# A change to a kernel

A Trainium2 kernel in raw Bass. Each change is traced through the code before it is run; then its result is given, and at the end why.

## The inputs

From the reference program:

~~~python
D_MODEL = 2048
BATCH = 1
SEQ = 256
DEPTH = 1
DEC_BATCH = 8
DEC_SEQ = 8
PAST_LEN = 2048
PAGE_SIZE = 128
HEAD_DIM = 128
FOX_HEADS = 8
FOX_WIDTH = FOX_HEADS * HEAD_DIM
NSA_HEADS = 8
NSA_KV_GROUPS = 2
HEADS_PER_GROUP = NSA_HEADS // NSA_KV_GROUPS
NSA_WIDTH = NSA_HEADS * HEAD_DIM
KV_WIDTH = NSA_KV_GROUPS * HEAD_DIM
N_NSA_BRANCHES = 3
N_MIXERS = 2
CMP_BLOCK = 32
CMP_STRIDE = 16
SEL_BLOCK = 64
N_SELECT = 16
N_LOCAL_SEL = 2
WINDOW = 512
N_GROUPS = 4
EXPERTS_PER_GROUP = 8
N_EXPERTS = N_GROUPS * EXPERTS_PER_GROUP
TOP_K_IN_GROUP = 2
D_FF_EXPERT = 256
ROPE_THETA = 10000.0
NORM_EPS = 1e-6
Q_BLOCK = 128
SEL_Q_BLOCK = 32
POOL_NUM = 5
POOL_DEN = 4
NEG_INF = -1e30
FORCE_SCORE = 1e9
IN_SIZES = (FOX_WIDTH, FOX_WIDTH, FOX_WIDTH, FOX_HEADS, NSA_WIDTH, KV_WIDTH, KV_WIDTH, KV_WIDTH, KV_WIDTH, KV_WIDTH, KV_WIDTH, NSA_HEADS * N_NSA_BRANCHES, N_MIXERS * D_MODEL)
IN_COLS = sum(IN_SIZES)
kernel_name = 'fox_nsa_gated_hybrid_hier_moe_step'
F32 = jnp.float32
~~~

The reference program's inputs, by name, type and shape:

~~~text
x_prompt: float32 [1, 256, 2048]
x_sample: float32 [8, 8, 2048]
cache_fox_k: float32 [1, 160, 128, 8, 128]
cache_fox_v: float32 [1, 160, 128, 8, 128]
cache_fox_logf: float32 [1, 160, 128, 8]
cache_cmp_k: float32 [1, 160, 128, 2, 128]
cache_cmp_v: float32 [1, 160, 128, 2, 128]
cache_slc_k: float32 [1, 160, 128, 2, 128]
cache_slc_v: float32 [1, 160, 128, 2, 128]
cache_win_k: float32 [1, 8, 512, 2, 128]
cache_win_v: float32 [1, 8, 512, 2, 128]
page_table: int32 [8, 16]
norm_mix: float32 [1, 2048]
w_in: float32 [1, 2048, 9760]
fox_f_bias: float32 [1, 8]
fox_q_norm: float32 [1, 128]
fox_k_norm: float32 [1, 128]
nsa_q_norm: float32 [1, 128]
nsa_k_norm: float32 [1, 128]
cmp_pos_k: float32 [1, 32, 128]
cmp_w1_k: float32 [1, 4096, 128]
cmp_w2_k: float32 [1, 128, 128]
cmp_pos_v: float32 [1, 32, 128]
cmp_w1_v: float32 [1, 4096, 128]
cmp_w2_v: float32 [1, 128, 128]
nsa_gate_bias: float32 [1, 24]
w_up_fox: float32 [1, 1024, 2048]
w_up_nsa: float32 [1, 1024, 2048]
w_out: float32 [1, 2048, 2048]
norm_ffn: float32 [1, 2048]
w_router_group: float32 [1, 2048, 4]
b_router_group: float32 [1, 4]
w_router_expert: float32 [1, 2048, 32]
b_router_expert: float32 [1, 32]
w_gate_e: float32 [1, 32, 2048, 256]
w_up_e: float32 [1, 32, 2048, 256]
w_down_e: float32 [1, 32, 256, 2048]
~~~

## The kernel

This version passes the check below. Parts that the changes do not touch are left out, as marked.

~~~python
from contextlib import ExitStack
import numpy as np
import concourse.bass as bass
from concourse import mybir
FP32 = mybir.dt.float32
I32 = mybir.dt.int32
ALU = mybir.AluOpType
ACT = mybir.ActivationFunctionType
AX = mybir.AxisListType
P = 128
DM = 2048
KD = DM // P
TP, NB, NT = 256, 8, 8
TS = NB * NT
T = TP + TS
# ... lines 16 to 24 left out
NE, NG, EPG, FF = 32, 4, 8, 256
# ... lines 26 to 53 left out
class Chain:
    def __init__(self, eng, sem):
        self.eng, self.sem, self.n = eng, sem, 0
    def __call__(self, ins):
        ins.then_inc(self.sem, 1)
        self.n = self.n + 1
        self.eng.wait_ge(self.sem, self.n)
# ... lines 61 to 64 left out
class Pieces:
    def __init__(self, region):
        self.region, self.at = region, 0
    def __call__(self, *shape):
        n = int(np.prod(shape[1:]))
        assert self.at + n <= self.region.shape[1], "the region is full"
        ap = self.region[0:shape[0], self.at:self.at + n]
        self.at += n
        if len(shape) == 3:
            return ap.rearrange("p (a b) -> p a b", a=shape[1])
        if len(shape) == 4:
            return ap.rearrange("p (a b c) -> p a b c", a=shape[1], b=shape[2])
        return ap
class Mem:
    def __init__(self, nc, ctx, mixer):
        def keep(name, *shape, dt=FP32):
            return ctx.enter_context(nc.sbuf_tensor(name, list(shape), dt))
        def sb(name, *shape, dt=FP32):
            return mixer.enter_context(nc.sbuf_tensor(name, list(shape), dt))
        def sem(name):
            return ctx.enter_context(nc.semaphore(name))
# ... lines 86 to 90 left out
        self.wring = sb("wring", P, SLOTS, DM)
        self.zt = sb("zt", P, NQK, T)
        self.vt = sb("vt", P, 3, NV, P)
        self.ut = sb("ut", P, KD, T)
        self.onsa = sb("onsa", P, H, T)
        self.gb = sb("gb", P, H * 3, TS)
        self.gtok = sb("gtok", P, 2, H * 3)
        self.small = sb("small", 64, T)
        self.snew_all = sb("snew", P, 3 * H * TS)
# ... lines 100 to 104 left out
        self.selmask_all = sb("selmask", P, PAGES * P)
        self.blockof = self.selmask_all[0:NSB, :]
        self.ncum = sb("ncum", P, NB, PAGES, FH)
        self.posc = sb("posc", P, 2)
# ... lines 109 to 113 left out
        self.utf = self.ut[:, :, :].rearrange("p k t -> p (k t)")
        self.tail = a[:, 2 * KD * T:KVS * 1024]
        self.h01 = a[:, KD * T:KD * T + 2 * DM].rearrange("p (b n) -> p b n", b=2)
        self.h2 = a[:, KD * T + 2 * DM:2 * KD * T].rearrange("p (q n) -> p q n", q=2)
# ... lines 118 to 120 left out
        self.pages = sb("pages", 1, NB * PAGES, dt=I32)
# ... lines 122 to 134 left out
def compress_stage(nc, m, a):
    with ExitStack() as ctx:
        def sem(name):
            return ctx.enter_context(nc.semaphore(name))
        rows = [x[:, 0:8192].rearrange("p (q v g i j) -> p q v g i j", q=PAGES, v=2, g=G, i=CSTR)
                for x in (m.flat, m.zt[:, :, :].rearrange("p j t -> p (j t)"))]
        room = Pieces(m.selmask_all)
# ... lines 142 to 144 left out
        hid_ready, out_done, out_kept = sem("hid_ready"), sem("out_done"), sem("out_kept")
# ... lines 146 to 149 left out
        def _(sp):
# ... lines 151 to 170 left out
        def _(pe):
# ... lines 172 to 193 left out
            def second(i, s, kv):
                first = isinstance(i, int)
                pe.wait_ge(hid_ready, i * 4 + (2 * s + kv + 1))
# ... lines 197 to 223 left out
        def _(act):
            def gelu(i, s, kv):
                act.wait_ge(sum_ready, i * 4 + (2 * s + kv + 1))
                nc.scalar.activation(hid[:, kv, :], pre[:, kv, :], ACT.Gelu_apprx_tanh,
                                     bias=m.posc[:, kv:kv + 1]).then_inc(hid_ready, 1)
# ... lines 229 to 240 left out
        def _(dve):
# ... lines 242 to 268 left out
def project_stage(nc, m, a):
    with ExitStack() as ctx:
        def sem(name):
            return ctx.enter_context(nc.semaphore(name))
# ... lines 273 to 276 left out
        one, two, three = Pieces(m.flat[:, KD * T + KD * 64 + 2 * T:8192]), Pieces(m.selmask_all), Pieces(m.snew_all)
# ... lines 278 to 289 left out
        base = list(m.w_uses)
        m.w_uses = [x + NW // SLOTS for x in base]
        block = ctx.enter_context(nc.Block())
        @block.sync
        def _(sp):
# ... lines 295 to 321 left out
            sp.dma_start(a["u_t"], m.ut[:, :, :]).then_inc(u_out, 16)
# ... lines 323 to 325 left out
        def _(pool):
# ... lines 327 to 332 left out
        def _(pe):
# ... lines 334 to 339 left out
            for k in range(KD):
                last = nc.tensor.matmul(m.bank[0:64, 1, 0:T], wsmall[:, k, :], m.ut[:, k, :],
                                        start=(k == 0), stop=(k == KD - 1))
            last.then_inc(small_done, 1)
            def product(n, s):
                pe.wait_ge(m.w_in[s], n * 4 - 4 * s + 16 * (base[s] + 1) if not isinstance(n, int)
                           else 16 * (base[s] + n // SLOTS + 1))
                if not (isinstance(n, int) and n < 2):
                    pe.wait_ge(z_kept, n - 1)
                for k in range(KD):
                    last = nc.tensor.matmul(m.bank[:, 2 + s % 2, 0:T], m.wring[:, s, k * P:(k + 1) * P], m.ut[:, k, :],
# ... lines 351 to 405 left out
        def _(act):
# ... lines 407 to 410 left out
            nc.scalar.activation(rs[:, :], m.bank[:, 0, 0:T], ACT.Sqrt, bias=m.eps[:, :], scale=1.0 / DM
# ... lines 412 to 450 left out
        def _(dve):
# ... lines 452 to 455 left out
            for k in range(KD):
                nc.vector.scalar_tensor_tensor(out=m.ut[:, k, :], in0=xt[:, k, :], scalar=m.p("norm_mix")[:, k:k + 1],
# ... lines 458 to 496 left out
def prompt_stage(nc, m, a):
    with ExitStack() as ctx:
        def sem(name):
            return ctx.enter_context(nc.semaphore(name))
        low, mid_ = Pieces(m.flat[:, 0:8192]), Pieces(m.utf)
# ... lines 502 to 526 left out
        idx = ctx.enter_context(nc.sbuf_tensor("idx", [P, 1], I32))
# ... lines 528 to 543 left out
        def _(sp):
# ... lines 545 to 550 left out
        def _(pool):
            pool.dma_start(idx[:, :], a["pages_col"]).then_inc(idx_in, 16)
            pool.wait_ge(idx_in, 16)
            pool.indirect_dma_start(out=arow[:, :], out_offset=None, in_=a["logf_pool"],
                                    in_offset=bass.IndirectOffsetOnAxis(ap=idx[:, :], axis=0)).then_inc(lf_in, 16)
        @block.tensor
        def _(pe):
# ... lines 558 to 685 left out
        def _(act):
# ... lines 687 to 726 left out
        def _(dve):
# ... lines 728 to 766 left out
            step(nc.vector.tensor_tensor(pair[:, 1, :], pair[:, 1, :], c("before"), ALU.mult))
# ... lines 768 to 833 left out
def decode_stage(nc, m, a):
    with ExitStack() as ctx:
        def sem(name):
            return ctx.enter_context(nc.semaphore(name))
        ring = [x.rearrange("p (q n) -> p q n", q=4) for x in
                (m.flat[:, 0:4 * PW], m.flat[:, 4 * PW:8 * PW], m.wflat[:, 0:4 * PW], m.utf[:, 0:4 * PW])]
        in_arena, in_wring = Pieces(m.flat[:, 8 * PW:KVS * 1024]), Pieces(m.wflat[:, 4 * PW:7168])
        in_vt = Pieces(m.vt[:, 0:2, :, :].rearrange("p a h d -> p (a h d)"))
# ... lines 842 to 860 left out
        def _(sp):
# ... lines 862 to 890 left out
        def _(pe):
# ... lines 892 to 1019 left out
        def _(act):
# ... lines 1021 to 1042 left out
        def _(dve):
# ... lines 1044 to 1112 left out
def merge_stage(nc, m, a):
    with ExitStack() as ctx:
        pieces = Pieces(m.tail)
        def sem(name):
            return ctx.enter_context(nc.semaphore(name))
# ... lines 1118 to 1127 left out
        base = list(m.w_uses)
        m.w_uses = [x + NW // SLOTS for x in base]
        block = ctx.enter_context(nc.Block())
        @block.sync
        def _(sp):
            sp.dma_start(m.ut[:, :, :], a["u_t"]).then_inc(u_in, 16)
# ... lines 1134 to 1142 left out
        def _(pe):
            def arrived(n, s):
                pe.wait_ge(m.w_in[s], 16 * (base[s] + 1) + 4 * (n - s))
            def column(j, jj):
# ... lines 1147 to 1149 left out
                for t in range(3):
                    s = (3 * jj + t) % SLOTS
                    arrived(j * 3 + t, s)
                    for k in range(KD):
                        w = m.wring[:, s, k * P:(k + 1) * P]
                        if t < 2:
                            last = nc.tensor.matmul(m.bank[:, bk + t, 0:T], w, m.ut[:, k, :], start=(k == 0),
# ... lines 1157 to 1189 left out
        def _(act):
            def gates(j, jj):
                for t in range(2):
                    act.wait_ge(tile_done, j * 3 + t + 1)
                    if t == 0 and not (isinstance(j, int) and j < 2):
                        act.wait_ge(mix_ready, j - 1)
                    nc.scalar.activation(sg[:, jj % 2, t, :], m.bank[:, 4 * (jj % 2) + t, 0:T], ACT.Sigmoid
                                         ).then_inc(sig_ready, 1)
            for j in range(4):
                gates(j, j)
            with act.Fori(1, KD // 4) as i:
                for jj in range(4):
                    gates(i * 4 + jj, jj)
            for half in range(2):
                for b in range(2):
                    act.wait_ge(h_ready, 5 * half + 2 * b + 2)
                    nc.scalar.activation(junk.rearrange("p (c n) -> p c n", c=2),
                                         h01[:, b, :].rearrange("p (c q n) -> p c q n", c=2, q=2)[:, :, half, :], ACT.Square,
                                         accum_out=m.ss[:, b, half:half + 1]).then_inc(ss_ready, 1)
                    act.wait_ge(ss_ready, 3 * half + b + 1)
                act.wait_ge(h_ready, 5 * half + 5)
                nc.scalar.activation(junk[:, 0:512], h2[:, half, :], ACT.Square,
                                     accum_out=m.ss[:, 2, half:half + 1]).then_inc(ss_ready, 1)
                act.wait_ge(ss_ready, 3 * half + 3)
        @block.vector
        def _(dve):
            with dve.Fori(0, KD // 4) as i:
                for jj in range(4):
                    j = i * 4 + jj
                    bk = 4 * (jj % 2)
                    dve.wait_ge(sig_ready, j * 2 + 2)
                    dve.wait_ge(tile_done, j * 3 + 3)
                    nc.vector.tensor_tensor(pa[:, :], m.bank[:, bk + 2, 0:T], sg[:, jj % 2, 0, :], ALU.mult)
                    nc.vector.tensor_tensor(pb[:, :], m.bank[:, bk + 3, 0:T], sg[:, jj % 2, 1, :], ALU.mult
                                            ).then_inc(dve_step, 1)
                    dve.wait_ge(dve_step, j + 1)
                    nc.vector.tensor_tensor(mix[:, bass.ds(j, 1), :].rearrange("p o t -> p (o t)"), pa[:, :], pb[:, :],
                                            ALU.add).then_inc(mix_ready, 1)
                    dve.wait_ge(mix_ready, j + 1)
            dve.wait_ge(x_in, 16)
            for half in range(2):
                dve.wait_ge(tile_done, 3 * KD + 8 * half + 8)
                for b in range(2):
                    for c in range(2):
                        hv = h01[:, b, c * 1024 + half * 512:c * 1024 + (half + 1) * 512]
                        nc.vector.tensor_tensor(hv, hv, m.bank[:, OB[half][2 * b + c], :], ALU.add).then_inc(h_ready, 1)
                hv = h2[:, half, :]
                nc.vector.tensor_tensor(hv, hv, m.bank[:, OB[half][4], :], ALU.add).then_inc(h_ready, 1)
TW = 32
NOV = 9
NX = 20
NTILE = NE + NX
NY = 10
SLOTS_E = NTILE * TW
NGRP = NTILE // 4
GU = KD * 2 * FF
DN = 2 * DM
E_LAYOUT = [("fold", P), ("tri2", P), ("stack", TW), ("slot0", NE), ("past", NE), ("upto", NE * NE), ("over", NOV),
            ("before", EPG * EPG), ("nth", NX), ("row", 1), ("half", 1)]
E_AT = {}
_at = 0
for _name, _n in E_LAYOUT:
    E_AT[_name] = (_at, _n)
# ... lines 1253 to 1275 stand in the diff
        self.hi_at, self.lo_at = sb("hi_at", P, 3, dt=I32), sb("lo_at", P, 3, dt=I32)
        self.hi2_at, self.lo2_at = sb("hi2_at", P, 1, dt=I32), sb("lo2_at", P, 1, dt=I32)
        self.w_hi, self.w_lo = sb("w_hi", P, 3), sb("w_lo", P, 3)
        self.w_at = sb("w_at", P, NX, dt=I32)
        self.tok_at = sb("tok_at", P, NGRP, dt=I32)
        self.un = m.flat[:, 0:KD * T]
        self.xg = m.flat[:, 0:DM]
        self.ut_x = m.flat[:, DM:2 * DM].rearrange("p (k t) -> p k t", k=KD)
        self.part = m.flat[:, 2 * DM:2 * DM + 512]
        self.yt = [m.flat[:, KD * T + 512 * s:KD * T + 512 * s + 512] for s in range(NY)]
# ... lines 1286 to 1299 stand in the diff
    with ExitStack() as ctx:
        pieces = Pieces(m.tail)
        def sem(name):
# ... lines 1303 to 1310 stand in the diff
        ge, gsel, gp, gs = pieces(P, 3, NG), pieces(P, 3, NG), pieces(P, 3), pieces(P, 3)
        et, ev, ew, es = pieces(P, 3, NG, EPG), pieces(P, 3, EPG), pieces(P, 3, EPG), pieces(P, 3)
        esel = pieces(P, 3, EPG)
        q1, q2 = pieces(P, 3, EPG, EPG), pieces(P, 3, EPG, EPG)
        comb, chosen = pieces(P, 3, NG, EPG), pieces(P, 3, NG, EPG)
        c9, o9, upto, end, base = more(P, NE, NOV), pieces(P, NE), pieces(P, NE, NE), pieces(P, NE), pieces(P, NE)
        ov, at1, val, top = pieces(P, 3, NE), pieces(P, 3, NE), pieces(P, 3, NE), pieces(P, 3, NE)
        hi, both, lo = pieces(P, 3), pieces(P, 3), pieces(P, 3)
        nxt, nth = more(P, NX, NE), pieces(P, NX)
        def c(name, rows=P):
            at, n = E_AT[name]
            return ec[0:rows, at:at + n]
        r_in, un_ready, un_out, fold_done, rs_ready = (
            sem("r_in"), sem("un_ready"), sem("un_out"), sem("fold_done"), sem("rs_ready"))
        tr_done, kept_a, kept_d, wr_ready = sem("tr_done"), sem("kept_a"), sem("kept_d"), sem("wr_ready")
        lg_done, lgt_ready, lt_done = sem("lg_done"), sem("lgt_ready"), sem("lt_done")
        dve_step, to_exp, exp_done = sem("dve_step"), sem("to_exp"), sem("exp_done")
        chosen_ready, rank_done, slots_ready, put, table_in = (
            sem("chosen_ready"), sem("rank_done"), sem("slots_ready"), sem("put"), sem("table_in"))
        NTR = 10
        block = ctx.enter_context(nc.Block())
        @block.sync
        def _(sp):
            sp.dma_start(wr[:, :, :], a["w_router"].rearrange("p (k c) -> p k c", k=KD)).then_inc(r_in, 16)
            sp.dma_start(br[:, :], a["b_router"].broadcast_to([P, NG + NE])).then_inc(r_in, 16)
            sp.dma_start(ec[:, :], a["e_consts"]).then_inc(r_in, 16)
# ... lines 1337 to 1344 stand in the diff
            pool.wait_ge(slots_ready, 1)
            for b in range(3):
                rows = P if b < 2 else TS
                for idx in (e.hi_at, e.lo_at):
                    pool.indirect_dma_start(out=a["slot_token"],
                                            out_offset=bass.IndirectOffsetOnAxis(ap=idx[0:rows, b:b + 1], axis=0),
                                            in_=e.token_id[0:rows, b:b + 1], in_offset=None).then_inc(put, 16)
            pool.wait_ge(put, 96)
            pool.dma_start(e.tok_at[:, :], a["slot_token"].rearrange("(g p) o -> p (g o)", p=P),
                           allow_slow_non_contiguous=True).then_inc(table_in, 16)
            pool.wait_ge(table_in, 16)
        @block.scalar
        def _(act):
            act.wait_ge(rs_ready, 1)
            nc.scalar.activation(rs, rs, ACT.Sqrt, bias=m.eps[:, :], scale=1.0 / DM).then_inc(rs_ready, 1)
            act.dma_start(a["h_kept"], m.flat[:, KD * T:2 * KD * T]).then_inc(un_out, 16)
            act.wait_ge(un_ready, 2)
            for b in range(2):
                act.dma_start(a["u_tok"][b * P:(b + 1) * P, :], un01[:, b, :]).then_inc(un_out, 16)
            act.wait_ge(un_ready, 3)
            for cc in range(2):
                act.dma_start(a["u_tok"][TP:T, cc * 1024:cc * 1024 + 1024],
                              un2[64 * cc:64 * cc + 64, :, :].rearrange("p q n -> p (q n)")).then_inc(un_out, 16)
            for n in range(0, NTR, 2):
                act.wait_ge(tr_done, n + 1)
                b, kg = n // 4, n % 4
                if n < 8:
                    nc.scalar.activation(ut[:, 4 * kg:4 * kg + 4, b * P:(b + 1) * P],
                                         m.bank[:, 1 + n % 4, :].rearrange("p (k t) -> p k t", k=4), ACT.Copy
                                         ).then_inc(kept_a, 1)
                else:
                    q = n - 8
                    for cc in range(2):
                        last = nc.scalar.activation(ut[:, 8 * cc + 4 * q:8 * cc + 4 * q + 4, TP:T], m.bank[
                            :, 1 + n % 4, :].rearrange("p (k c t) -> p k c t", k=4, c=2)[:, :, cc, :], ACT.Copy)
                    last.then_inc(kept_a, 1)
            act.wait_ge(lg_done, 1)
            nc.scalar.activation(lgt[:, 0:T], m.bank[0:NG + NE, 5, 0:T], ACT.Copy)
            nc.scalar.activation(lgt[:, T:3 * P], m.bank[0:NG + NE, 5, TP:T], ACT.Copy).then_inc(lgt_ready, 1)
            act.wait_ge(to_exp, 1)
            nc.scalar.activation(ge[:, :, :], ge[:, :, :], ACT.Exp).then_inc(exp_done, 1)
            act.wait_ge(to_exp, 2)
            nc.scalar.activation(ev[:, :, :], ev[:, :, :], ACT.Exp).then_inc(exp_done, 1)
            act.wait_ge(un_out, 80)
        @block.tensor
        def _(pe):
            pe.wait_ge(r_in, 64)
            pe.wait_ge(dve_step, 1)
            nc.tensor.matmul(m.bank[:, 0, 0:1], c("fold"), rs[:, 2:3], start=True, stop=True).then_inc(fold_done, 1)
            for n in range(NTR):
                pe.wait_ge(un_ready, min(n // 4 + 1, 3))
                if n >= 4:
                    pe.wait_ge((kept_a, kept_d)[n % 2], (n - 4) // 2 + 1)
                for j in range(4):
                    src = un01[:, n // 4, (n % 4 * 4 + j) * P:(n % 4 * 4 + j + 1) * P] if n < 8 else \
                        un2[:, n - 8, j * P:(j + 1) * P]
                    last = nc.tensor.transpose(m.bank[:, 1 + n % 4, j * P:(j + 1) * P], src, m.c("ident"))
                last.then_inc(tr_done, 1)
            pe.wait_ge(kept_a, 5)
            pe.wait_ge(kept_d, 5)
            pe.wait_ge(wr_ready, 1)
            for k in range(KD):
                last = nc.tensor.matmul(m.bank[0:NG + NE, 5, 0:T], wr[:, k, :], ut[:, k, :],
# ... lines 1408 to 1410 left out
            for b in range(3):
                last = nc.tensor.transpose(m.bank[:, 6, b * 36:(b + 1) * 36], lgt[:, b * P:(b + 1) * P],
                                           m.c("ident")[0:NG + NE, 0:NG + NE])
# ... lines 1414 to 1416 left out
            rank = m.bank[:, 7, 0:3 * NE].rearrange("p (b e) -> p b e", b=3)
# ... lines 1418 to 1420 left out
            for out, lhs2 in ((rank[:, 2, :], c("tri2", TS)), (m.bank[:, 7, 3 * NE:4 * NE], m.c("ones", TS))):
# ... lines 1422 to 1426 left out
        def _(dve):
# ... lines 1428 to 1440 left out
            nc.vector.tensor_tensor(wr[:, :, :], wr[:, :, :], bc(m.p("norm_ffn"), NG + NE), ALU.mult
                                    ).then_inc(wr_ready, 1)
            for n in range(1, NTR, 2):
                dve.wait_ge(tr_done, n + 1)
                b, kg = n // 4, n % 4
                if n < 8:
                    nc.vector.tensor_copy(ut[:, 4 * kg:4 * kg + 4, b * P:(b + 1) * P],
                                          m.bank[:, 1 + n % 4, :].rearrange("p (k t) -> p k t", k=4)
                                          ).then_inc(kept_d, 1)
                else:
                    q = n - 8
                    for cc in range(2):
                        last = nc.vector.tensor_copy(ut[:, 8 * cc + 4 * q:8 * cc + 4 * q + 4, TP:T], m.bank[
# ... lines 1454 to 1484 left out
                last = nc.vector.tensor_reduce(ev[:, t, :], et[:, t, :, :].rearrange("p g e -> p e g"), AX.X, ALU.add)
            step(last)
            step(nc.vector.tensor_reduce(es[:, :], ev[:, :, :], AX.X, ALU.max))
            nc.vector.tensor_tensor(ev[:, :, :], ev[:, :, :], bc(es[:, :], EPG), ALU.subtract).then_inc(to_exp, 1)
            dve.wait_ge(exp_done, 1)
            step(nc.vector.tensor_reduce(gp[:, :], ge[:, :, :], AX.X, ALU.add))
            step(nc.vector.reciprocal(gp[:, :], gp[:, :]))
            dve.wait_ge(exp_done, 2)
            step(nc.vector.tensor_reduce(es[:, :], ev[:, :, :], AX.X, ALU.add))
            step(nc.vector.reciprocal(es[:, :], es[:, :]))
            step(nc.vector.tensor_tensor(ev[:, :, :], ev[:, :, :], bc(es[:, :], EPG), ALU.mult))
            ranks(ev, ew, EPG)
            step(nc.vector.tensor_scalar(esel[:, :, :], ew[:, :, :], 2.0, None, ALU.is_lt))
            for t in range(3):
                last = nc.vector.tensor_tensor(chosen[:, t, :, :], bc(gsel[:, t, :], EPG), mid(esel[:, t, :], NG),
                                               ALU.mult)
            last.then_inc(chosen_ready, 1)
            step(nc.vector.tensor_tensor(ew[:, :, :], esel[:, :, :], ev[:, :, :], ALU.mult))
            step(nc.vector.tensor_reduce(es[:, :], ew[:, :, :], AX.X, ALU.add))
            step(nc.vector.reciprocal(es[:, :], es[:, :]))
            step(nc.vector.tensor_tensor(es[:, :], es[:, :], gp[:, :], ALU.mult))
            step(nc.vector.tensor_tensor(ew[:, :, :], ew[:, :, :], bc(es[:, :], EPG), ALU.mult))
            for t in range(3):
                last = nc.vector.tensor_tensor(comb[:, t, :, :], bc(gsel[:, t, :], EPG), mid(ew[:, t, :], NG), ALU.mult)
            step(last)
            dve.wait_ge(rank_done, 1)
            count = m.bank[:, 7, 3 * NE:4 * NE]
            rank = m.bank[:, 7, 0:3 * NE].rearrange("p (b e) -> p b e", b=3)
            nc.vector.tensor_scalar(ov[:, :, :], rank, TW + 0.5, None, ALU.is_gt)
            nc.vector.tensor_tensor(at1[:, :, :], rank, mid(c("slot0"), 3), ALU.add)
            step(nc.vector.tensor_tensor(c9[:, :, :], bc(count, NOV), mid(c("over"), NE), ALU.is_ge))
            step(nc.vector.tensor_reduce(o9, c9[:, :, :], AX.X, ALU.add))
            step(nc.vector.tensor_tensor(upto[:, :, :], mid(o9, NE), c("upto").rearrange("p (j i) -> p j i", i=NE),
                                         ALU.mult))
            step(nc.vector.tensor_reduce(end, upto[:, :, :], AX.X, ALU.add))
            step(nc.vector.tensor_tensor(base, end, o9, ALU.subtract))
            step(nc.vector.scalar_tensor_tensor(out=base, in0=base, scalar=float(TW), in1=c("past"), op0=ALU.mult,
                                                op1=ALU.add))
            step(nc.vector.tensor_tensor(ov[:, :, :], ov[:, :, :], mid(base, 3), ALU.mult))
            step(nc.vector.tensor_tensor(at1[:, :, :], at1[:, :, :], ov[:, :, :], ALU.add))
            ch = chosen.rearrange("p b g e -> p b (g e)")
            cm = comb.rearrange("p b g e -> p b (g e)")
            step(nc.vector.tensor_tensor(val[:, :, :], at1[:, :, :], ch, ALU.mult))
            nc.vector.tensor_reduce(both, val[:, :, :], AX.X, ALU.add)
            step(nc.vector.tensor_reduce(hi, val[:, :, :], AX.X, ALU.max))
            nc.vector.tensor_tensor(top[:, :, :], val[:, :, :], bc(hi, NE), ALU.is_equal)
            step(nc.vector.tensor_tensor(lo, both, hi, ALU.subtract))
            nc.vector.tensor_scalar(e.hi_at[:, :], hi, -1.0, None, ALU.add)
            nc.vector.tensor_scalar(e.lo_at[:, :], lo, -1.0, None, ALU.add).then_inc(slots_ready, 1)
            nc.vector.scalar_tensor_tensor(out=e.hi2_at[:, :], in0=hi[:, 2:3], scalar=2.0, in1=c("half"), op0=ALU.mult,
                                           op1=ALU.add)
            nc.vector.scalar_tensor_tensor(out=e.lo2_at[:, :], in0=lo[:, 2:3], scalar=2.0, in1=c("half"), op0=ALU.mult,
                                           op1=ALU.add)
            step(nc.vector.tensor_tensor(top[:, :, :], top[:, :, :], cm, ALU.mult))
            nc.vector.tensor_reduce(e.w_hi[:, :], top[:, :, :], AX.X, ALU.add)
            step(nc.vector.tensor_tensor(val[:, :, :], cm, top[:, :, :], ALU.subtract))
            nc.vector.tensor_reduce(e.w_lo[:, :], val[:, :, :], AX.X, ALU.add)
            step(nc.vector.tensor_tensor(nxt[:, :, :], mid(end, NX), bc(c("nth"), NE), ALU.is_lt))
            step(nc.vector.tensor_reduce(nth, nxt[:, :, :], AX.X, ALU.add))
            step(nc.vector.tensor_scalar(e.w_at[:, :], nth, float(P), c("row"), ALU.mult, ALU.add))
def experts_stage(nc, m, e, a):
    with ExitStack() as ctx:
        def sem(name):
# ... lines 1548 to 1558 stand in the diff
        hb = back[:, 5 * DM:5 * DM + KD * T]
        hb01 = hb[:, 0:2 * DM].rearrange("p (b n) -> p b n", b=2)
        h_in = sem("h_in")
# ... lines 1562 to 1585 stand in the diff
            sp.wait_ge(m.stores, 7 * 16)
        @block.gpsimd
        def _(pool):
            def gather(n):
                g = GROUPS[n]
                if n:
                    pool.wait_ge(xt_done, 4 * n)
                pool.indirect_dma_start(out=e.xg, out_offset=None, in_=a["u_tok"],
# ... lines 1594 to 1609 stand in the diff
            gather(0)
            load_gu(0)
            n = 1
            for i, (kind, x) in enumerate(ORDER):
                while n < NGRP and FIRST_USE[GROUPS[n - 1]] <= i + 1:
                    gather(n)
                    n += 1
                if kind == "more":
                    if x + 1 < NX:
                        load_gu(x + 1)
                    load_dn(x)
            for s in range(NY):
                pool.wait_ge(y_free[s], 16 * ((NTILE - s + NY - 1) // NY))
            pool.wait_ge(dn_done, NTILE)
            for b in range(3):
                for j in range(2):
                    idx = (e.hi_at, e.lo_at)[j][:, b:b + 1] if b < 2 else (e.hi2_at, e.lo2_at)[j][:, :]
                    src = a["y_slot"] if b < 2 else a["y_slot"].rearrange("r (c n) -> (r c) n", c=2)
                    pool.indirect_dma_start(out=got[b][j], out_offset=None, in_=src,
                                            in_offset=bass.IndirectOffsetOnAxis(ap=idx, axis=0)).then_inc(back_in, 16)
        @block.tensor
        def _(pe):
            pe.wait_ge(e.small_in, 16)
            def turn(n):
                g = GROUPS[n]
                pe.wait_ge(xg_in, 16 * n + 16)
                for kg in range(4):
                    if n or kg >= 2:
                        pe.wait_ge(ut_ready, 4 * n + kg - 1)
                    for j in range(4):
                        k = 4 * kg + j
                        last = nc.tensor.transpose(m.bank[:, 2 + kg % 2, j * P:(j + 1) * P], e.xg[:, k * P:(k + 1) * P],
                                                   m.c("ident"))
                    last.then_inc(xt_done, 1)
            def first(i):
# ... lines 1645 to 1668 stand in the diff
                    pe.wait_ge(hid_ready, i - 1)
                for f in range(4):
                    last = nc.tensor.matmul(m.bank[:, 4 + i % 2, f * TW:(f + 1) * TW], e.part[:, f * P:(f + 1) * P],
                                            e.stack[:, :], start=True, stop=True)
                last.then_inc(st_done, 1)
# ... lines 1674 to 1685 stand in the diff
                    for j in range(4):
                        cols = j * 512
                        last = nc.tensor.matmul(m.bank[j * TW:(j + 1) * TW, 6 + i % 2, :],
                                                e.hid[:, i % 2, f * TW:(f + 1) * TW], w[:, f, cols:cols + 512],
                                                start=(f == 0), stop=(f == 1))
                last.then_inc(dn_done, 1)
            n = 0
            for i in range(NTILE + 2):
                while n < NGRP and FIRST_USE[GROUPS[n]] <= i + 1:
                    turn(n)
                    n += 1
                if i < NTILE:
                    first(i)
                if 1 <= i <= NTILE:
                    middle(i - 1)
                if i >= 2:
                    second(i - 2)
        @block.scalar
# ... lines 1704 to 1710 stand in the diff
                if 0 <= i < NTILE:
                    act.wait_ge(st_done, i + 1)
                    if i >= 2:
                        act.wait_ge(hid_ready, i - 1)
                    nc.scalar.activation(e.sg[:, i % 2, :], m.bank[:, 4 + i % 2, 0:2 * TW], ACT.Silu
                                         ).then_inc(silu_ready, 1)
                if i >= 3:
                    j = i - 3
                    act.wait_ge(y_ready, j + 1)
                    act.dma_start(a["y_slot"][TILE_OF[j] * TW:(TILE_OF[j] + 1) * TW, :].rearrange(
                        "t (j n) -> j t n", j=4), e.yt[j % NY]).then_inc(y_free[j % NY], 16)
        @block.vector
        def _(dve):
            def keep(n):
                g = GROUPS[n]
# ... lines 1726 to 1736 stand in the diff
                                            m.bank[:, 2 + kg % 2, :].rearrange("p (k t) -> p k t", k=4),
                                            bc(m.p("norm_ffn")[:, 4 * kg:4 * kg + 4], P), ALU.mult).then_inc(ut_ready, 1)
            n = 0
            for i in range(NTILE + 2):
                while n < NGRP and FIRST_USE[GROUPS[n]] <= i + 1:
                    keep(n)
                    n += 1
                if 1 <= i <= NTILE:
                    j = i - 1
                    dve.wait_ge(silu_ready, j + 1)
                    if j >= 2:
                        dve.wait_ge(dn_done, j - 1)
                    nc.vector.tensor_tensor(e.hid[:, j % 2, 0:2 * TW], m.bank[:, 4 + j % 2, 2 * TW:4 * TW],
                                            e.sg[:, j % 2, :], ALU.mult).then_inc(hid_ready, 1)
                if i >= 2:
                    j = i - 2
                    dve.wait_ge(dn_done, j + 1)
                    if j >= NY:
                        dve.wait_ge(y_free[j % NY], 16 * (j // NY))
                    nc.vector.tensor_copy(e.yt[j % NY], m.bank[:, 6 + j % 2, :]).then_inc(y_ready, 1)
            dve.wait_ge(h_in, 16)
            dve.wait_ge(back_in, 96)
            for j in range(2):
                w = (e.w_hi, e.w_lo)[j]
                if j:
                    dve.wait_ge(add_step, 3)
                for b in range(2):
                    nc.vector.scalar_tensor_tensor(out=hb01[:, b, :], in0=got[b][j], scalar=w[:, b:b + 1],
                                                   in1=hb01[:, b, :], op0=ALU.mult, op1=ALU.add).then_inc(add_step, 1)
                hv = hb[:, 2 * DM:2 * DM + 1024]
                nc.vector.scalar_tensor_tensor(out=hv, in0=got[2][j], scalar=w[:, 2:3], in1=hv, op0=ALU.mult,
                                               op1=ALU.add).then_inc(add_step, 1)
def layer_program(nc, a):
    with ExitStack() as ctx:
        with ExitStack() as mixer:
            m = Mem(nc, ctx, mixer)
            compress_stage(nc, m, a)
            project_stage(nc, m, a)
            prompt_stage(nc, m, a)
            decode_stage(nc, m, a)
            merge_stage(nc, m, a)
        e = ExpertMem(nc, ctx, m)
        route_stage(nc, m, e, a)
        experts_stage(nc, m, e, a)
def shape_constants():
    c = {}
    i = np.arange(P)
    c["ident"] = np.eye(P)
    c["ones"] = np.ones((P, P))
    half = P // 2
    rot = np.zeros((P, P))
    rot[i[half:], i[:half]] = -1.0
    rot[i[:half], i[half:]] = 1.0
    c["rot"] = rot
    c["tri"] = (i[:, None] <= i[None, :])
    c["pageoff"] = (i[:, None] // PAGES == i[None, :] // PAGES) & (i[:, None] < i[None, :])
    inv = (10000.0 ** (-np.arange(half, dtype=np.float32) / half)).astype(np.float32)
    pos = np.concatenate([np.arange(TP), PAST + np.arange(TS) % NT]).astype(np.float32)
    ang = (pos[None, :] * np.concatenate([inv, inv])[:, None]).astype(np.float32)
    c["cos"], c["sin"] = np.cos(ang), np.sin(ang)
    diag = np.where(i[None, :] <= i[:, None], 0.0, NEG)
# ... lines 1798 to 1824 left out
def expert_constants():
# ... lines 1826 to 1828 left out
    e = np.arange(NE)
    c["slot0"] = np.broadcast_to(TW * e, (P, NE))
    c["past"] = np.broadcast_to(TW * (NE - 1) - TW * e, (P, NE))
    c["upto"] = np.broadcast_to((e[None, :] <= e[:, None]).reshape(1, -1), (P, NE * NE))
# ... lines 1833 to 1835 left out
    c["nth"] = np.broadcast_to(np.arange(NX) + 0.5, (P, NX))
# ... lines 1837 to 1845 left out
def kernel(**inputs):
# ... lines 1847 to 1850 left out
    sizes = [FH * P] * 3 + [FH, H * P] + [G * P] * 6 + [3 * H, DM, DM]
# ... lines 1852 to 1856 left out
    x = np.concatenate([i["x_prompt"].reshape(TP, DM), i["x_sample"].reshape(TS, DM)])
# ... lines 1858 to 1860 left out
    small = np.zeros((DM, 64), np.float32)
# ... lines 1862 to 1867 left out
    w_out = i["w_out"][0].reshape(8, 2, P, 2, 2, 512).transpose(4, 0, 2, 1, 3, 5).reshape(16, P, DM)
    arrays["w_merge"] = np.concatenate([np.stack([ga, gb, ups], axis=1).reshape(3 * KD, P, DM), w_out])
    gu = np.concatenate([i["w_gate_e"][0], i["w_up_e"][0]], axis=2)
    arrays["w_gu"] = gu.reshape(NE, KD, P, 2 * FF).transpose(0, 2, 1, 3).reshape(NE * P, KD * 2 * FF)
    arrays["w_dn"] = i["w_down_e"][0].reshape(NE, 2, P, DM).transpose(0, 2, 1, 3).reshape(NE * P, 2 * DM)
    x01 = x[0:TP].reshape(2, P, DM).transpose(1, 0, 2).reshape(P, 2 * DM)
# ... lines 1874 to 1894 left out
    arrays["w_router"] = np.concatenate([i["w_router_group"][0], i["w_router_expert"][0]], axis=1).reshape(
        KD, P, NG + NE).transpose(1, 0, 2).reshape(P, KD * (NG + NE))
    arrays["b_router"] = np.concatenate([i["b_router_group"][0], i["b_router_expert"][0]]).reshape(1, NG + NE)
# ... lines 1898 to 1905 left out
    arrays["params"] = np.concatenate([params[n] for n, _ in P_LAYOUT], axis=1)
# ... lines 1907 to 1913 left out
    a["u_tok"] = nc.dram_tensor("u_tok", (T, DM), FP32, kind="Internal").ap()
    a["h_kept"] = nc.dram_tensor("h_kept", (P, KD * T), FP32, kind="Internal").ap()
    a["y_slot"] = nc.dram_tensor("y_slot", (SLOTS_E, DM), FP32, kind="Internal").ap()
# ... lines 1917 to 1920 left out
    y01 = o["y_tok"][:, 0:2 * DM].reshape(P, 2, DM).transpose(1, 0, 2).reshape(TP, DM)
    y2 = o["y_tok"][:, 2 * DM:].reshape(2, TS, 1024).transpose(1, 0, 2).reshape(TS, DM)
# ... lines 1923 to 1933 left out
    res = (y[0:TP].reshape(1, TP, DM), y[TP:T].reshape(NB, NT, DM),
# ... lines 1935 to 1939 left out
~~~

## The check

Each version is built for the chip and then run in the instruction-level simulator with its race detector on. The run must end, and the outputs must be finite and agree with the reference within bounds. A version can fail by a data race, a semaphore race, a deadlock, NaN or inf, wrong values, a read of memory that it has not written, or a refusal by the build. The simulator fills memory that was never written with NaN and refuses most reads of bytes that still belong to an earlier tile.

## Change 1, to the kernel above

~~~diff
--- before.py
+++ after.py
@@ -1253,23 +1253,24 @@
     _at += _n
 E_COLS = _at
 def share(n):
-    return (n * NX + NE // 2 - 1) // (NE - 1)
+    return n * NX // (NE - 1)
 ORDER = [x for n in range(NE) for x in [("more", o) for o in range(share(n - 1) if n else 0, share(n))] + [("base", n)]]
 TILE_OF = [n if kind == "base" else NE + n for kind, n in ORDER]
 GROUPS = list(dict.fromkeys(t // 4 for t in TILE_OF))
 FIRST_USE = {g: min(i for i, t in enumerate(TILE_OF) if t // 4 == g) for g in GROUPS}
 LAST_USE = {g: max(i for i, t in enumerate(TILE_OF) if t // 4 == g) for g in GROUPS}
 AT = {x: i for i, x in enumerate(ORDER)}
+RING, PARTS = 3, 2
+KP = KD // PARTS
+TURN = [sum(1 for p in range(i % RING, i + 1, RING) if ORDER[p][0] == "base") for i in range(NTILE)]
 class ExpertMem:
     def __init__(self, nc, ctx, m):
         def sb(name, *shape, dt=FP32):
             return ctx.enter_context(nc.sbuf_tensor(name, list(shape), dt))
         def sem(name):
             return ctx.enter_context(nc.semaphore(name))
-        self.wgu = sb("wgu", P, 2, KD, 2 * FF)
-        self.wgu_x = sb("wgu_x", P, KD, 2 * FF)
-        self.wdn = sb("wdn", P, 2, 2, DM)
-        self.wdn_x = sb("wdn_x", P, 2, DM)
+        self.wgu = sb("wgu", P, RING, KD, 2 * FF)
+        self.wdn = sb("wdn", P, RING, 2, DM)
         self.stack = sb("stack", P, TW)
         self.sg = sb("sg", P, 2, 64)
         self.token_id = sb("token_id", P, 3, dt=I32)
@@ -1286,14 +1287,15 @@
         self.ut_b = m.tail.rearrange("p (s k t) -> p s k t", s=2, k=KD)
         at = P_AT["w2_k"][0]
         self.hid = m.par[:, at:at + 256].rearrange("p (s n) -> p s n", s=2)
-        self.gu_in = [[sem(f"gu_in{s}_{c}") for c in range(4)] for s in range(2)]
-        self.dn_in = [sem(f"dn_in{s}") for s in range(2)]
+        self.gu_in = [[sem(f"gu_in{s}_{c}") for c in range(PARTS)] for s in range(RING)]
+        self.dn_in = [sem(f"dn_in{s}") for s in range(RING)]
         self.small_in = sem("e_small_in")
-def load_base(eng, e, a, n):
-    s = n % 2
-    for c in range(4):
-        eng.dma_start(e.wgu[:, s, 4 * c:4 * c + 4, :].rearrange("p k n -> p (k n)"),
-                      a["w_gu"][n * P:(n + 1) * P, c * DM:(c + 1) * DM]).then_inc(e.gu_in[s][c], 16)
+def load_gu_part(eng, e, a, i, c):
+    n, s = ORDER[i][1], i % RING
+    eng.dma_start(e.wgu[:, s, KP * c:KP * c + KP, :].rearrange("p k n -> p (k n)"),
+                  a["w_gu"][n * P:(n + 1) * P, c * KP * 2 * FF:(c + 1) * KP * 2 * FF]).then_inc(e.gu_in[s][c], 16)
+def load_dn_tile(eng, e, a, i):
+    n, s = ORDER[i][1], i % RING
     eng.dma_start(e.wdn[:, s, :, :].rearrange("p f n -> p (f n)"), a["w_dn"][n * P:(n + 1) * P, :]
                   ).then_inc(e.dn_in[s], 16)
 def route_stage(nc, m, e, a):
@@ -1303,8 +1305,8 @@
             return ctx.enter_context(nc.semaphore(name))
         un01 = e.un[:, 0:2 * DM].rearrange("p (b n) -> p b n", b=2)
         un2 = e.un[:, 2 * DM:].rearrange("p (q n) -> p q n", q=2)
-        ut = e.wgu_x[:, :, :].rearrange("p k n -> p (k n)")[:, 0:KD * T].rearrange("p (k t) -> p k t", k=KD)
-        more = Pieces(e.wdn_x[:, :, :].rearrange("p f n -> p (f n)"))
+        ut = e.wgu[:, 2, :, :].rearrange("p k n -> p (k n)")[:, 0:KD * T].rearrange("p (k t) -> p k t", k=KD)
+        more = Pieces(e.wdn[:, 2, :, :].rearrange("p f n -> p (f n)"))
         wr, ec = more(P, KD, NG + NE), more(P, E_COLS)
         br, lgt, lg = more(P, NG + NE), pieces(NG + NE, 3 * P), pieces(P, 3, NG + NE)
         rs = pieces(P, 3)
@@ -1337,8 +1339,10 @@
             sp.dma_start(e.token_id[:, :], a["token_id"]).then_inc(r_in, 16)
             at, n = E_AT["stack"]
             sp.dma_start(e.stack[:, :], a["e_consts"][:, at:at + n]).then_inc(e.small_in, 16)
-            for n in range(2):
-                load_base(sp, e, a, n)
+            for i in range(2):
+                for c in range(PARTS):
+                    load_gu_part(sp, e, a, i, c)
+                load_dn_tile(sp, e, a, i)
         @block.gpsimd
         def _(pool):
             pool.wait_ge(r_in, 64)
@@ -1548,11 +1552,11 @@
             return ctx.enter_context(nc.semaphore(name))
         xg_in, xt_done, ut_ready = sem("xg_in"), sem("xt_done"), sem("ut_ready")
         gu_x_in, dn_x_in = sem("gu_x_in"), sem("dn_x_in")
-        gu_done, part_ready, st_done, silu_ready, hid_ready = (
-            sem("gu_done"), sem("part_ready"), sem("st_done"), sem("silu_ready"), sem("hid_ready"))
+        gu_part, part_ready, st_done, silu_ready, hid_ready = (
+            sem("gu_part"), sem("part_ready"), sem("st_done"), sem("silu_ready"), sem("hid_ready"))
         dn_done, y_ready, y_free, y_tail, back_in = (
             sem("dn_done"), sem("y_ready"), [sem(f"y_free{s}") for s in range(NY)], sem("y_tail"), sem("back_in"))
-        add_step, gu_free = sem("add_step"), sem("gu_free")
+        add_step = sem("add_step")
         back = e.wgu[:, :, :, :].rearrange("p s k n -> p (s k n)")
         got = [[back[:, (2 * b + j) * DM:(2 * b + j + 1) * DM] for j in range(2)] for b in range(2)]
         got.append([back[:, 4 * DM + j * 1024:4 * DM + (j + 1) * 1024] for j in range(2)])
@@ -1562,24 +1566,17 @@
         block = ctx.enter_context(nc.Block())
         @block.sync
         def _(sp):
-            def load_gu(n):
-                for c in range(4):
-                    if c < 3:
-                        sp.wait_ge(gu_free, 3 * (n - 2) + c + 1)
-                    else:
-                        sp.wait_ge(gu_done, AT["base", n - 2] + 1)
-                    sp.dma_start(e.wgu[:, n % 2, 4 * c:4 * c + 4, :].rearrange("p k n -> p (k n)"),
-                                 a["w_gu"][n * P:(n + 1) * P, c * DM:(c + 1) * DM]).then_inc(e.gu_in[n % 2][c], 16)
-            def load_dn(n):
-                sp.wait_ge(dn_done, AT["base", n - 2] + 1)
-                sp.dma_start(e.wdn[:, n % 2, :, :].rearrange("p f n -> p (f n)"), a["w_dn"][n * P:(n + 1) * P, :]
-                             ).then_inc(e.dn_in[n % 2], 16)
-            for n in range(2, NE + 2):
-                if n < NE:
-                    load_gu(n)
-                if n >= 4:
-                    load_dn(n - 2)
-            sp.wait_ge(gu_done, NTILE)
+            for i in range(2, NTILE + 2):
+                if i < NTILE and ORDER[i][0] == "base":
+                    for c in range(PARTS):
+                        if i >= RING:
+                            sp.wait_ge(gu_part, PARTS * (i - RING) + c + 1)
+                        load_gu_part(sp, e, a, i, c)
+                if i >= 4 and ORDER[i - 2][0] == "base":
+                    if i - 2 >= RING:
+                        sp.wait_ge(dn_done, i - 2 - RING + 1)
+                    load_dn_tile(sp, e, a, i - 2)
+            sp.wait_ge(gu_part, PARTS * (NTILE))
             sp.dma_start(hb, a["h_kept"]).then_inc(h_in, 16)
             sp.wait_ge(add_step, 6)
             sp.dma_start(a["y_tok"], hb).then_inc(m.stores, 16)
@@ -1594,16 +1591,18 @@
                                         in_offset=bass.IndirectOffsetOnAxis(ap=e.tok_at[:, g:g + 1], axis=0),
                                         bounds_check=T - 1, oob_is_err=False).then_inc(xg_in, 16)
             def load_gu(x):
-                if x:
-                    pool.wait_ge(gu_done, AT["more", x - 1] + 1)
-                pool.indirect_dma_start(out=e.wgu_x[:, :, :].rearrange("p k n -> p (k n)"), out_offset=None,
+                i = AT["more", x]
+                if i >= RING:
+                    pool.wait_ge(gu_part, PARTS * (i - RING + 1))
+                pool.indirect_dma_start(out=e.wgu[:, i % RING, :, :].rearrange("p k n -> p (k n)"), out_offset=None,
                                         in_=a["w_gu"],
                                         in_offset=bass.IndirectOffsetOnAxis(ap=e.w_at[:, x:x + 1], axis=0),
                                         bounds_check=NE * P - 1, oob_is_err=False).then_inc(gu_x_in, 16)
             def load_dn(x):
-                if x:
-                    pool.wait_ge(dn_done, AT["more", x - 1] + 1)
-                pool.indirect_dma_start(out=e.wdn_x[:, :, :].rearrange("p f n -> p (f n)"), out_offset=None,
+                i = AT["more", x]
+                if i >= RING:
+                    pool.wait_ge(dn_done, i - RING + 1)
+                pool.indirect_dma_start(out=e.wdn[:, i % RING, :, :].rearrange("p f n -> p (f n)"), out_offset=None,
                                         in_=a["w_dn"],
                                         in_offset=bass.IndirectOffsetOnAxis(ap=e.w_at[:, x:x + 1], axis=0),
                                         bounds_check=NE * P - 1, oob_is_err=False).then_inc(dn_x_in, 16)
@@ -1645,24 +1644,21 @@
                 kind, x = ORDER[i]
                 t = TILE_OF[i]
                 g = t // 4
-                if kind == "base":
-                    w, u = e.wgu[:, x % 2, :, :], e.ut_b[:, g % 2, :, :]
-                else:
+                w, u = e.wgu[:, i % RING, :, :], e.ut_b[:, g % 2, :, :] if kind == "base" else e.ut_x
+                if kind == "more":
                     pe.wait_ge(gu_x_in, 16 * x + 16)
-                    w, u = e.wgu_x[:, :, :], e.ut_x
                 pe.wait_ge(ut_ready, 4 * GROUPS.index(g) + 4)
                 if i >= 2:
                     pe.wait_ge(part_ready, i - 1)
                 lo = t % 4 * TW
                 for k in range(KD):
                     q = k % 4
-                    if kind == "base" and q == 0:
-                        pe.wait_ge(e.gu_in[x % 2][k // 4], 16 * (x // 2 + 1))
+                    if kind == "base" and k % KP == 0:
+                        pe.wait_ge(e.gu_in[i % RING][k // KP], 16 * TURN[i])
                     last = nc.tensor.matmul(m.bank[q * TW:(q + 1) * TW, i % 2, :], u[:, k, lo:lo + TW], w[:, k, :],
                                             start=(k < 4), stop=(k >= KD - 4))
-                    if kind == "base" and q == 3 and k < KD - 1:
-                        last.then_inc(gu_free, 1)
-                last.then_inc(gu_done, 1)
+                    if k % KP == KP - 1:
+                        last.then_inc(gu_part, 1)
             def middle(i):
                 pe.wait_ge(part_ready, i + 1)
                 if i >= 2:
@@ -1674,12 +1670,11 @@
             def second(i):
                 kind, x = ORDER[i]
                 pe.wait_ge(hid_ready, i + 1)
+                w = e.wdn[:, i % RING, :, :]
                 if kind == "base":
-                    pe.wait_ge(e.dn_in[x % 2], 16 * (x // 2 + 1))
-                    w = e.wdn[:, x % 2, :, :]
+                    pe.wait_ge(e.dn_in[i % RING], 16 * TURN[i])
                 else:
                     pe.wait_ge(dn_x_in, 16 * x + 16)
-                    w = e.wdn_x[:, :, :]
                 if i >= 2:
                     pe.wait_ge(y_ready, i - 1)
                 for f in range(2):
@@ -1704,7 +1699,7 @@
         def _(act):
             for i in range(NTILE + 3):
                 if i < NTILE:
-                    act.wait_ge(gu_done, i + 1)
+                    act.wait_ge(gu_part, PARTS * (i + 1))
                     if i >= 1:
                         act.wait_ge(st_done, i)
                     nc.scalar.activation(e.part, m.bank[:, i % 2, :], ACT.Copy).then_inc(part_ready, 1)
@@ -1726,11 +1721,11 @@
                 if g < NE // 4:
                     u = e.ut_b[:, g % 2, :, :]
                     if g >= 2:
-                        dve.wait_ge(gu_done, LAST_USE[g - 2] + 1)
+                        dve.wait_ge(gu_part, PARTS * (LAST_USE[g - 2] + 1))
                 else:
                     u = e.ut_x
                     if g > NE // 4:
-                        dve.wait_ge(gu_done, LAST_USE[g - 1] + 1)
+                        dve.wait_ge(gu_part, PARTS * (LAST_USE[g - 1] + 1))
                 for kg in range(4):
                     dve.wait_ge(xt_done, 4 * n + kg + 1)
                     nc.vector.tensor_tensor(u[:, 4 * kg:4 * kg + 4, :],
~~~

### Trace

1. The hunks in order.
 - `share(n)` becomes `n * NX // (NE - 1)`, which changes ORDER and with it AT, FIRST_USE, LAST_USE and GROUPS. New names are RING=3, PARTS=2, KP=8 and TURN.
 - ExpertMem: `wgu`/`wgu_x` and `wdn`/`wdn_x` become three-slot rings. `gu_in` becomes 3x2 semaphores and `dn_in` 3.
 - `load_base` becomes `load_gu_part` and `load_dn_tile`.
 - Route: `ut` and `more` move to slot 2; the initial loads on SP cover tiles 0 and 1.
 - Experts: `gu_done` and `gu_free` become `gu_part`.
 - SP's load loop, and Pool's `load_gu`/`load_dn`, now go by tile position.
 - PE `first`/`second`, ACT's wait and DVE's `keep` use the new slots and counts.

2. ORDER by hand. share(0..10) = 0,0,1,1,2,3,3,4,5,5,6. Positions: 0 base0, 1 base1, 2 more0, 3 base2, 4 base3, 5 more1, 6 base4, 7 more2, 8 base5, 9 base6, 10 more3, 11 base7, 12 more4, 13 base8, up to 50 more19, 51 base31. share(31)=20, so all 52 tiles appear. Extra tiles lie 2 or 3 positions apart, and both gaps occur: 2 to 5 is three, 5 to 7 is two.

3. Space and shapes. The old gate/up buffers were 65536 + 32768 bytes, the new one 3 x 32768 = 98304. The old down buffers were 32768 + 16384, the new one 49152. The totals are equal. `wgu[:, 2]` has 8192 columns, and `ut` needs KD*T = 16*320 = 5120. A part moves 8*512 = 4096 columns on both sides. Semaphores get fewer. Closed.

4. Does a load reach slot 2 while routing still uses it? In route, tiles 0 and 1 go to slots 0 and 1 only. The first load to slot 2 is `load_gu(0)` at i=2, in the next stage's block, where the old `load_gu(0)` also wrote the buffer that held `ut`. The new SP loop skips i=2 because it is "more". The slot stays with routing until its block has ended, as far as the printed block structure shows.

5. Base loads on SP. Tile 3 waits `gu_part` >= 2*0+c+1, that is 1 or 2. PE increments at k=7 and k=15 of each `first`, so these are tile 0's halves. Tile 8, slot 2, waits 11 or 12, which are the halves of tile 5 (more1). PE waits `gu_x_in` before those, so the earlier gather has landed. Tile 51 waits 97 or 98, tile 48's halves. MATMULs complete in program order by the Trainium skill's TensorE page, so the increment at k=7 covers k=0..6.

6. Counts for `gu_in`. TURN[0]=1, TURN[3]=2, TURN[6]=3, TURN[9]=4; slot 2 gives TURN[8]=1 because positions 2 and 5 are extras. Can two base loads share one semaphore in flight? The load of tile i follows `first(i-3)`, which on PE follows the wait for the slot's previous base load. No; `gu_in` holds. `dn_in`: tile 3 waits `dn_done` >= 1, tile 51 waits 49, each after `second(i-3)`. Closed the same way.

7. Deadlock. SP at loop i waits `first(i-3)` and then `second(i-5)`; the down load it issues for i-2 is needed by PE in iteration i, so SP has room. Pool at position 2 calls `load_gu(1)`, waiting `gu_part` >= 6, that is `first(2)`, whose weights `load_gu(0)` has already issued; `load_dn(0)` follows, and PE needs it in iteration 4. With the largest gap of 3, `load_gu(x+1)` waits for the `first` of tile AT[x], before PE needs `load_dn(x)`. At position 5 `gather(3)` waits `xt_done` >= 12, from turn(2) in PE iteration 5. DVE's keep for group 9 waits 2*(10+1)=22, and turn(3) lies in iteration 11 after `first(10)`. No cycle appears.

8. The tail. `back` spans columns 0..15359, in slots 0 and 1. The load of `hb` waits `gu_part` >= 104 = 2*52, and the gathers into `got` wait `dn_done` >= 52. Every load was consumed before those values. Closed.

9. Pool's extras share one counter, `gu_x_in`, over a rotating slot. PE waits `pe.wait_ge(gu_x_in, 16 * x + 16)`. Can load x+1 be in flight beside load x? Before the change `load_gu(x)` waited for `AT["more", x - 1] + 1` tiles, so the previous extra had been consumed and its full 16 had arrived. Now the wait is `PARTS * (i - RING + 1)`.
 For x=1, i=5, slot 2: it waits 6, tile 2 = more0, which consumed load 0. Ordered.
 For x=2, i=7, slot 1: it waits 2*5 = 10, that is `first(4)`, base3. PE waits `gu_x_in` >= 32 for load 1 only in `first(5)`. So `first(4)` says nothing about load 1.

10. Does something else on Pool close it? Between the two calls stand `load_dn(0)` (no wait, i=2) and `gather(3)` at loop 5. The latter waits `xt_done` >= 12 from turn(2), which PE issues in iteration 5 before `first(5)`; it too precedes the wait for load 1. No Pool line waits on `gu_x_in`. Load 2 can therefore be issued before the wait for load 1.
 `first(5)` waits for 32, meant as 16 from load 0 and 16 from load 1. If load 1 were still in flight then, increments of load 2 could fill in for missing ones of load 1. The Trainium skill's DMA page describes this: with two DMAs in flight on one semaphore, the wait can pass before the earlier one has landed, and placing both on one queue does not order them.

11. The down side has waits of the same form. `load_dn(2)` waits `dn_done` >= 5, that is `second(4)`, while load 1 on `dn_x_in` is consumed only in `second(5)`, which waits 32. So on `dn_x_in` loads 1 and 2 can overlap. On `gu_x_in` such an overlap exists at positions 10 and 12. `xg_in` stays sound, because `gather(n)` waits for the transposes of gather n-1.

12. Remaining places. `keep` waits `PARTS * (LAST_USE[..] + 1)`, and ACT waits `PARTS * (i + 1)`; both equal the old meaning. The slots of x=1 (2) and x=2 (1) differ, so the two DMAs do not overwrite one another; the fault lies in the wait, and a PE read of slot 2 before load 1 is whole would follow from it.

13. Weighing. Space, base counts, tail and progress close. The fault met first is likely the shared `gu_x_in`, on which no Pool line waits before it issues the next load. It follows from the positions on every run, whereas stale weights depend on timing. The forecast is a semaphore race on `gu_x_in`, with `dn_x_in` behind it.

Verdict before the run: it fails with a semaphore race (chance of passing: 10 in 100).

### Result

The version failed with a semaphore race.

~~~text
SemaphoreRace: PE (I-10710) waits for semaphore $232 dn_x_in >= 32, which can be met by Pool (I-10190) (incremented it to 32) and also by Pool (I-10198) (incremented it to 48): on hardware the wait may pass after either.
~~~

## Trying a fix

Steps 9 to 11 found it, step 11 for `dn_x_in`: $232 >= 32 is the wait for x=1, and Pool I-10198's increment to 48 is load 2. The repair can separate neighbouring extras on both counters; alternating by `x % 2` does so.

~~~diff
--- before.py
+++ after.py
@@ -1552,5 +1552,5 @@
             return ctx.enter_context(nc.semaphore(name))
         xg_in, xt_done, ut_ready = sem("xg_in"), sem("xt_done"), sem("ut_ready")
-        gu_x_in, dn_x_in = sem("gu_x_in"), sem("dn_x_in")
+        gu_x_in, dn_x_in = [sem(f"gu_x_in{s}") for s in range(2)], [sem(f"dn_x_in{s}") for s in range(2)]
         gu_part, part_ready, st_done, silu_ready, hid_ready = (
             sem("gu_part"), sem("part_ready"), sem("st_done"), sem("silu_ready"), sem("hid_ready"))
@@ -1598,5 +1598,5 @@
                                         in_=a["w_gu"],
                                         in_offset=bass.IndirectOffsetOnAxis(ap=e.w_at[:, x:x + 1], axis=0),
-                                        bounds_check=NE * P - 1, oob_is_err=False).then_inc(gu_x_in, 16)
+                                        bounds_check=NE * P - 1, oob_is_err=False).then_inc(gu_x_in[x % 2], 16)
             def load_dn(x):
                 i = AT["more", x]
@@ -1606,5 +1606,5 @@
                                         in_=a["w_dn"],
                                         in_offset=bass.IndirectOffsetOnAxis(ap=e.w_at[:, x:x + 1], axis=0),
-                                        bounds_check=NE * P - 1, oob_is_err=False).then_inc(dn_x_in, 16)
+                                        bounds_check=NE * P - 1, oob_is_err=False).then_inc(dn_x_in[x % 2], 16)
             gather(0)
             load_gu(0)
@@ -1647,5 +1647,5 @@
                 w, u = e.wgu[:, i % RING, :, :], e.ut_b[:, g % 2, :, :] if kind == "base" else e.ut_x
                 if kind == "more":
-                    pe.wait_ge(gu_x_in, 16 * x + 16)
+                    pe.wait_ge(gu_x_in[x % 2], 16 * (x // 2 + 1))
                 pe.wait_ge(ut_ready, 4 * GROUPS.index(g) + 4)
                 if i >= 2:
@@ -1675,5 +1675,5 @@
                     pe.wait_ge(e.dn_in[i % RING], 16 * TURN[i])
                 else:
-                    pe.wait_ge(dn_x_in, 16 * x + 16)
+                    pe.wait_ge(dn_x_in[x % 2], 16 * (x // 2 + 1))
                 if i >= 2:
                     pe.wait_ge(y_ready, i - 1)
~~~

Extras sharing a semaphore are now x and x+2, at least four positions apart. The later load waits for the tile three positions before its own, which PE processes after tile AT[x], so the earlier wait has passed. Both gate/up and down loads are covered. Two semaphores are added, returning to the count before change 1. Waits on buffers stay as they were, so no deadlock is added. A second hidden fault is the main remaining risk. Chance of passing: 90 in 100.

The patched version passed the check.

The pass confirms that the race named at `dn_x_in` is gone and that no other fault showed, in the simulator and not on a chip. The patch cures it: no wait on a buffer is added and the overlap of neighbouring extra loads stays. It gives up two more semaphores. No run tested the `gu_x_in` hunks alone.

## Why change 1 failed

The deciding rule is on the Trainium skill's DMA page: two DMAs in flight on one semaphore can fill each other's count. It reports stale data on trn2, so a chip could read stale weights (not run). In the kernel before the change, `load_dn` waited `dn_done` >= `AT["more", x - 1] + 1`, and `load_gu` had the same form on `gu_done`, so the previous extra had been consumed first.

The trace in hindsight. Steps 9 to 11 decided it: the two-position gap from 5 to 7 leaves loads 1 and 2 in flight on one counter. Step 11 gives the wait for 32 in `second(5)`, though it omits that `load_gu(3)`, which Pool runs first, waits `gu_part` >= 2*(10-3+1) = 16 and so holds `load_dn(2)` until `first(7)`. PE runs `first(7)` before `second(5)`, so that does not order them.

Step 13 expected the race at `gu_x_in`, "with `dn_x_in` behind it"; the run named `dn_x_in`. That `load_gu(4)` can be issued at `gu_part` >= 20, before the wait for 64 in `first(10)`, follows from the code, but no run named a race there.

The pass of the patched version agrees, in the simulator, with the closures on space, deadlock, base counts and tail.

To carry over. When separate buffers become a ring whose loads wait only for the slot's last reader, check for every completion semaphore still shared across slots that the next load on it is ordered after the wait for the previous load, or after the previous load's full count has arrived. Use the smallest gap between such loads.
